# A change to a kernel

A Trainium2 kernel in raw Bass. Each change is traced through the code before it is run; then its result is given, and at the end why.

## The inputs

From the reference program:

~~~python
D_MODEL = 1024
BATCH = 1
SEQ = 512
DEPTH = 2
N_EVEN = (DEPTH + 1) // 2
N_ODD = DEPTH // 2
GLA_HEADS = 4
GLA_DK = 64
GLA_DV = 128
GLA_GATE_RANK = 16
GLA_GATE_TAU = 16.0
GLA_CHUNK = 64
DSA_HEADS = 4
DSA_HEAD_DIM = 128
IDX_HEADS = 8
IDX_DIM = 64
DSA_TOPK = 256
POOL_WINDOWS = (2, 4, 8, 16)
POOL_GROUPS = 4
POOL_CH = 128
SB_HEADS = 4
SB_HEAD_DIM = 128
BLOCK_Q = 128
ROPE_THETA = 10000.0
NORM_EPS = 1e-6
D_FF = ((8 * D_MODEL + 3 * 256 - 1) // (3 * 256)) * 256
AB_SPLITS = (GLA_HEADS * GLA_DK, GLA_HEADS * GLA_DK, GLA_HEADS * GLA_DV, GLA_GATE_RANK,
             GLA_HEADS * GLA_DV,
             DSA_HEADS * DSA_HEAD_DIM, DSA_HEADS * DSA_HEAD_DIM, DSA_HEADS * DSA_HEAD_DIM,
             IDX_HEADS * IDX_DIM, IDX_DIM, IDX_HEADS)
AB_IN = sum(AB_SPLITS)
D_MIX_AB = GLA_HEADS * GLA_DV + DSA_HEADS * DSA_HEAD_DIM
CD_SPLITS = (POOL_GROUPS * POOL_CH, SB_HEADS * SB_HEAD_DIM, SB_HEADS * SB_HEAD_DIM,
             SB_HEADS * SB_HEAD_DIM)
def setup_inputs(seed=0):
    out = dict(first_inputs(seed))
    for name, value in second_inputs(seed + 1).items():
        if name != "x":
            out[name + "_2"] = value
    return out
def setup_inputs(seed=0):
    import zlib
    import numpy as np
    out = dict(_drawn_inputs(seed))
    spreads = {}
    factors = {'gla_gate_b': 8.0,
     'gla_out_norm': 2.89,
     'dsa_q_norm': 8.0,
     'dsa_k_norm': 8.0,
     'sb_q_norm': 6.277,
     'sb_k_norm': 6.545,
     'diff_lambda_2': 6.458,
     'diff_subln_w_2': 7.854,
     'norm2_w_2': 3.494,
     'final_norm_w_2': 2.838}
    for name, (base, spread) in spreads.items():
        noise = np.random.default_rng([zlib.crc32(name.encode()), seed]).standard_normal(out[name].shape)
        drawn = base * np.exp(spread * noise) if base else spread * noise
        out[name] = __import__('jax').numpy.asarray(drawn.astype(out[name].dtype))
    for name, factor in factors.items():
        out[name] = (out[name] * factor).astype(out[name].dtype)
    return out
~~~

## The kernel

This version passes the check below. Parts that the changes do not touch are left out, as marked.

~~~python
import numpy as np
from contextlib import ExitStack
import concourse.bass as bass
from concourse import mybir
F32 = mybir.dt.float32
F32R = mybir.dt.float32r
I32 = mybir.dt.int32
ALU = mybir.AluOpType
ACT = mybir.ActivationFunctionType
AX = mybir.AxisListType.X
P = 128
D = 1024
KC = D // P
S = 512
NT = S // P
META = 16
SM = S + META
UNIT = 1024
RING = 4
DEPTH = 2
D_FF = 2816
FF = D_FF // P
FFU = 3
# ... lines 24 to 29 left out
TOPK = 128
RH, RDV = 4, 256
# ... lines 32 to 41 left out
    at = 0
# ... lines 43 to 55 left out
ADA_FIRST = 2 * D // S
ADA_REST = 6
ADA_LATE = FF // 2 - 1
ADA_LAST = DEPTH * 6 * D // S - ADA_FIRST - ADA_REST - ADA_LATE
assert ADA_LAST == NT
# ... lines 61 to 67 left out
LATE_TILES = [*(("qk", t) for t in (0, 4, 1, 5, 2, 6, 3, 7)), *(("gr", t) for t in range(4))]
QK_TILES = [t for name, t in LATE_TILES if name == "qk"]
ATT_AT, GO_AT, GO_SUM_AT = (9, 13, 17, 20), (11, 15, 19, 23), (12, 16, 20, 24)
KV_AT = (3, 5)
REST_SUM_AT = (9, 13, 17, 21)
STEPS = [(i, hd) for hd in range(DH) for i in range(NT)]
SCORES_AT, TRANSPOSES_AT, OUTPUTS_AT = 8, 10, 11
# ... lines 75 to 85 stand in the diff
def build(nc, A, plan):
    ctx = ExitStack()
    with ctx:
        def sb(name, shape, dt=F32):
            return ctx.enter_context(nc.sbuf_tensor(name, shape, dt))
        sems = {}
        def sem(name):
            if name not in sems:
                sems[name] = ctx.enter_context(nc.semaphore(name))
            return sems[name]
        filled = [sem(f"filled{s}") for s in range(RING)]
        emptied = [sem(f"emptied{s}") for s in range(RING)]
        upper_made = [sem(f"upper_made{s}") for s in range(RING)]
        lower_made = [sem(f"lower_made{s}") for s in range(RING)]
        full = [sem(f"full{b}") for b in range(8)]
        drained = [sem(f"drained{b}") for b in range(8)]
        ring_at = -(-nc.sbuf_base // 32) * 32
        ring = sb("ring", [P, RING, UNIT])
# ... lines 104 to 117 left out
        rs = sb("rs", [P, 2, S])
# ... lines 119 to 123 left out
        ps = ctx.enter_context(nc.psum_tensor("ps", [P, 8, S], F32))
# ... lines 125 to 133 left out
        AFTER_UPPERS = KC * SM + RING * UNIT
# ... lines 135 to 145 left out
        TEMP, BIAS = (5, 7), (4, 7)
# ... lines 147 to 165 left out
        eps_col, one_col = small[:, 0:1], small[:, 1:2]
        neg_lam, subln_s, sbq_s = small[:, 2:3], small[:, 3:4], small[:, 4:5]
        lam_e = small[:, 6:8]
        L0, at0 = area(AFTER_UPPERS, ("tabs", 4, S), ("qk", 8, S), ("gk", 2, S), ("gq", 2, S), ("gr", 4, S), ("gv", NT, S),
                       ("dv", NT, S), ("idx", 5, S), ("iw", 4, IH), ("keep1", 2 * P), ("top", 16), ("dec", 2, NCH),
                       ("stat", 4, 4), ("att", 4, P))
        G, _ = area(at0, ("gb", 2, S), ("gL", 2, S), ("eb", 2, S), ("QD", 2, S), ("KD", 2, S),
                    ("st", 2, NCH, P), ("ada_acc", S), ("ada_w", 2, S))
        T, _ = area(at0, ("P", 2, S), ("PT", 2, S))
# ... lines 175 to 183 left out
        QD, KD = G["QD"], G["KD"]
# ... lines 185 to 196 left out
        def mix_halves(k):
            return mix_half[:, MIX_HI[k], :], mix_half[:, 4 + (k + DH if k < GH else k - GH), :]
        L1, _ = area(AFTER_UPPERS, ("qk", 8, S), ("sv", NT, S), ("gap1", 2, S), ("L", 4, S), ("nl", 4, S), ("pool", 4, S),
# ... lines 200 to 206 left out
        def cd_halves(k):
            return (cd_half[:, 26 + k, :], cd_half[:, 22 + k, :]) if k < 4 else (cd_half[:, k, :], cd_half[:, k - 4, :])
        RET, atd = area(AFTER_UPPERS, ("rg", 8, S), ("rq", 4, S), ("rk", 4, SM), ("dq", 8, S), ("dk", 8, SM),
                        ("rv", NT, D), ("rvm", D), ("dist", SM))
        R2, _ = area(atd, ("decay", RH, SM), ("sT", 2, S))
# ... lines 212 to 231 left out
        CV_U = flat[:, 4 * SM + 16:6 * SM + 16].rearrange("p (a b) -> p a b", b=SM)
        spill = nc.dram_tensor("spill", (P, KC, S), F32).ap()
        uses = {}
        last_tile = {}
# ... lines 236 to 244 stand in the diff
                eng.wait_ge(full[b], full_count[name])
            return b
        def was_drained(eng, name, i=None):
            b, k = uses[name]
            eng.wait_ge(drained[b], k + 1 if i is None else i + (k + 1))
        def x_chunk(eng, st, k):
            b, use = uses[(st, "y", k % 4)]
            eng.wait_ge(drained[b], use + k // 4 + 1)
        block = ctx.enter_context(nc.Block())
        units = []
        state = {"u": 0}
        nuse = [0] * 8
        nfull = [0] * 8
        @block.tensor
        def _(pe):
            def claim(b, name, unit_ends=False):
                if nuse[b]:
                    pe.wait_ge(drained[b], nuse[b])
                uses[name] = (b, nuse[b])
                nuse[b] += 1
                if not unit_ends:
                    nfull[b] += 1
                    full_count[name] = nfull[b]
# ... lines 268 to 271 left out
            def unit():
                u = state["u"]
                state["u"] += 1
                pe.wait_ge(lower_made[u % RING], u // RING + 1)
                return u % RING
            def products(out, s, k, hi, lo, start, stop):
                upper, lower = uppers[:, s, k * P:(k + 1) * P], lowers[:, s, k * P:(k + 1) * P]
                pe.matmul(out, upper, hi, start=start, stop=False)
                pe.matmul(out, upper, lo, start=False, stop=False)
                return pe.matmul(out, lower, hi, start=False, stop=stop)
            def stream(name, first, count):
                units.append((name, first, count))
# ... lines 284 to 287 left out
            def fm_tile(name, b, rhs, st=None, halfway=None):
# ... lines 289 to 297 left out
                mm.then_inc(emptied[s], 1)
# ... lines 299 to 304 left out
            def raw_tile(st, n, b, s, raw, shifted):
# ... lines 306 to 323 left out
                mm.then_inc(emptied[s], 1)
# ... lines 325 to 332 left out
            def wide_tile(name, b, st=None):
# ... lines 334 to 344 left out
                mm.then_inc(emptied[s], 1)
# ... lines 346 to 385 left out
            def sb_part(h):
                if h in SB_AT:
                    sb_scores(SB_AT.index(h))
                if h - 2 in SB_AT:
                    hd = SB_AT.index(h - 2)
                    sb_after(hd, (3, 2), 7)
                    sb_after(hd, (1,), 1 if hd < 2 else 7)
                if h - 3 in SB_AT:
                    sb_after(SB_AT.index(h - 3), (0,), 7)
                if h in SB_OUT_AT:
                    sb_outputs(SB_OUT_AT.index(h))
                if h - 3 in POOL_AT:
                    pool_map(POOL_AT.index(h - 3))
# ... lines 399 to 431 stand in the diff
                        between(2 * j)
                    s = unit()
                    for kk in range(2):
# ... lines 435 to 439 left out
                        tokens = [(first + i, i, ps[:, first + i, :], slice(off + i * P, off + (i + 1) * P)) for i in range(NT)]
# ... lines 441 to 448 left out
                    mm.then_inc(emptied[s], 1)
                with_unit(*[(name, i) for i in (*range(NT), *(["m"] if meta is not None else []))])
            def column_sum(name, b, src, sem_in, count, n=S):
                claim(b, name)
                pe.wait_ge(sem_in, count)
                pe.matmul(ps[:, b, 0:n], ones[:, :], src, start=True, stop=True).then_inc(full[b], 1)
            loop = {}
            def ring_loop(n_iter, per_iter):
                assert per_iter % RING == 0
                base = state["u"]
                state["u"] += n_iter * per_iter
                loop.update(base=base, step=per_iter // RING)
                def slot(i, n):
                    u = base + n
                    pe.wait_ge(lower_made[u % RING], i * (per_iter // RING) + (u // RING + 1))
                    return u % RING
                return slot
            def bank_loop(n_iter, banks, names, per_result=1):
                base = {}
                for n, (b, name) in enumerate(zip(banks, names)):
                    uses[name] = (b, nuse[b])
                    u = loop["base"] + (n + 1) * per_result - 1
                    by_unit[name] = (emptied[u % RING], u // RING + 1, loop["step"])
                    base[b] = nuse[b]
                    nuse[b] += n_iter
                def take(i, b):
                    pe.wait_ge(drained[b], i + base[b])
                return take
# ... lines 477 to 524 left out
            def ffn(st, layer):
                stream(f"w1_{layer}", 0, 2 * FF)
                slot = ring_loop(FF // 2, 4)
                take = bank_loop(FF // 2, range(4), [(st, "up", q) for q in range(4)])
                for q in range(4):
# ... lines 530 to 536 stand in the diff
                        s = slot(i, q)
                        for k in range(KC):
                            if q == 0:
                                normed(st, k)
# ... lines 541 to 546 stand in the diff
                    pe.wait_ge(sem("meta_squared"), 1)
                    for k in range(KC):
                        mm = pe.matmul(ps[:, 6, 0:META], ones[:, :], sq[:, 0, k * META:(k + 1) * META],
                                       start=k == 0, stop=k == KC - 1)
                    mm.then_inc(full[6], 1)
                stream(f"w2_{layer}", 0, KC * FFU)
                slot = ring_loop(2, 4 * FFU)
                last_tile[st] = loop["base"] + (KC - 1) * FFU
                hidden = {FF - 2: (drained[1], nuse[1]), FF - 1: (drained[3], nuse[3])}
                take = bank_loop(2, range(4), [(st, "y", q) for q in range(4)], FFU)
                def down_tile(i, q):
                    take(i, q)
                    for f in range(FF):
                        if f % 8 == 0:
                            s = slot(i, FFU * q + f // 8)
                        if q == 0 and f in hidden:
                            pe.wait_ge(*hidden[f])
                        mm = products(ps[:, q, :], s, f % 8, hid[:, 0, f, :], hid[:, 1, f, :],
                                      f == 0, f == FF - 1)
                        if f % 8 == 7:
                            mm.then_inc(emptied[s], 1)
                    mm.then_inc(emptied[s], 1)
# ... lines 569 to 573 left out
                                claim(7, "late2", True)
                            ada_sum("last", n - 1, C("chunk_carry"), ps[:, 7, (n - 1) * NT:n * NT])
                else:
                    with pe.Fori(0, 2) as i:
# ... lines 578 to 604 stand in the diff
                take = bank_loop(2, range(4), [(st, "y", q) for q in range(4)])
                with pe.Fori(0, 2) as i:
                    for q in range(4):
                        take(i, q)
                        s = slot(i, q)
                        for k in range(KC):
                            if q == 0:
                                pe.wait_ge(sem(st + "_split"), k + 1)
                            mm = products(ps[:, q, :], s, k, *src(k), k == 0, k == KC - 1)
                        mm.then_inc(emptied[s], 1)
# ... lines 615 to 618 left out
            def first_pair():
                stream("ab", 0, 1)
                stream("ab", 17, 1)
                late = 3
# ... lines 623 to 625 left out
                claim(b12, ("qk", 12), True)
                s = unit()
                with_unit("misc")
                for n in range(KC + late):
                    if n < KC:
# ... lines 631 to 635 left out
                        if n == KC - 1:
                            mm.then_inc(emptied[s], 1)
# ... lines 638 to 642 left out
                mm.then_inc(emptied[s12], 1)
# ... lines 644 to 675 left out
                    fm_tile(("qk", t), next_bank(), x_halves,
                            halfway=(lambda: idx_swap(TURN_ORDER[n - 1])) if n > 1 else gate_in)
# ... lines 678 to 700 left out
            def states(p):
                was_drained(pe, ("gv", NT - 1))
                was_drained(pe, ("kdT", p))
                for n in range(NCH - 1):
# ... lines 705 to 707 left out
                    for hh in range(2):
                        head = 2 * p + hh
# ... lines 710 to 764 left out
            def late_part(h):
# ... lines 766 to 774 left out
                if h in GO_SUM_AT:
                    head = GO_SUM_AT.index(h)
# ... lines 777 to 875 left out
            def branch(st, src, uname, src_done):
                stream(uname, 0, 2 * KC)
                slot = ring_loop(KC // 2, 4)
                take = bank_loop(KC // 2, range(4), [(st, "b", q) for q in range(4)])
# ... lines 880 to 943 left out
            def conv_piece(t, what):
# ... lines 945 to 958 left out
                else:
                    with_unit((name, t, half))
                    mm.then_inc(emptied[s], 1)
# ... lines 962 to 982 left out
            for half in range(2):
                st = f"f2{half}"
                stream("up2", half * HALF2, HALF2)
                slot = ring_loop(HALF2 // 4, 4)
                take = bank_loop(HALF2 // 4, range(4), [(st, "up", q) for q in range(4)])
# ... lines 988 to 991 left out
                with pe.Fori(1 - half, HALF2 // 4) as i:
                    for q in range(4):
                        take(i, q)
                        s = slot(i, q)
                        for k in range(KC):
                            mm = products(ps[:, q, :], s, k, x_hi[:, k, :], x_lo[:, k, :], k == 0, k == KC - 1)
                        mm.then_inc(emptied[s], 1)
                stream("down2", half * KC * 2, KC * 2)
                slot = ring_loop(2, 8)
                hidden = {HALF2 - 4 + b: (drained[b], nuse[b]) for b in range(4)}
                take = bank_loop(2, range(4), [(st, "y", q) for q in range(4)], 2)
                with pe.Fori(0, 2) as i:
                    for q in range(4):
                        take(i, q)
                        for f in range(HALF2):
                            if f % 8 == 0:
                                s = slot(i, 2 * q + f // 8)
                            if q == 0 and f in hidden:
                                pe.wait_ge(*hidden[f])
                            mm = products(ps[:, q, :], s, f % 8, hid2[:, 0, f, :], hid2[:, 1, f, :],
                                          f == 0, f == HALF2 - 1)
                            if f % 8 == 7:
                                mm.then_inc(emptied[s], 1)
# ... lines 1015 to 1022 stand in the diff
        def _(sp):
# ... lines 1024 to 1038 stand in the diff
            sp.wait_ge(sem("stored"), 16 * KC)
        @block.scalar
        def _(act):
            chain = [0]
            def link(ins):
                chain[0] += 1
                ins.then_inc(sem("act_chain"), 1)
                act.wait_ge(sem("act_chain"), chain[0])
            def f(out, in_, func, **kw):
                return act.activation(out, in_, func, **kw)
            def drain(ins, b):
                return ins.then_inc(drained[b], 1)
            def drain_link(ins, name):
                drain(ins, uses[name][0])
                was_drained(act, name)
            act.dma_start(vecs[:, :], A["vecs"]).then_inc(sem("vecs_loaded"), 16)
            act.dma_start(L0["qk"][:, 0, :].bitcast(I32), A["positions"].partition_broadcast(P)).then_inc(sem("pos_loaded"), 16)
# ... lines 1056 to 1060 left out
            f(cond[:, :], V("c", 0, KC), ACT.Silu).then_inc(sem("cond_ready"), 1)
            def tables():
                act.preload_act_table_set("natural_log_exp_and_others")
            def rstd(out, name, count, done):
                b = ready(act, name)
                drain_link(f(out, ps[:, b, 0:out.shape[-1]], ACT.Ln, scale=1.0 / count, bias=eps_col), name)
                f(out, out, ACT.Exp, scale=-0.5).then_inc(done, 1)
# ... lines 1068 to 1074 left out
            def scale(st, k, weight):
# ... lines 1076 to 1080 left out
                f(ps[:, TEMP[k % 2], :], xres[:, k, :], ACT.Copy, scale=weight[:, k:k + 1]).then_inc(sem("x_scaled"), 1)
            def root(st):
                b = ready(act, (st, "ss"))
                link(f(tail_rs, ps[:, b, :], ACT.Ln, scale=1.0 / D, bias=eps_col))
                f(ps[:, b, :], tail_rs, ACT.Exp, scale=-0.5).then_inc(sem("x_root"), 1)
                f(tail_rs, tail_rs, ACT.Exp, scale=-0.5).then_inc(sem("x_root"), 1)
            def late_load(unit, m):
                act.dma_start(late_w[m][:, :, :], A["ada_late"][unit, :, :, :]).then_inc(sem(f"late_filled{m}"), 16)
# ... lines 1089 to 1103 left out
            def ffn_pass(st, i, late=0):
                for p in range(2):
# ... lines 1106 to 1110 left out
                    else:
                        b = ready(act, g, i)
                        act.wait_ge(drained[uses[u][0]], i + uses[u][1])
                        drain(f(gate[:, p, :], ps[:, b, :], ACT.Silu), b)
# ... lines 1115 to 1118 left out
            def last_load(unit):
                act.dma_start(last_w[unit % 2], A["ada_late"][ADA_LATE * ADA_UNITS + unit, :, :, :])\
                    .then_inc(sem(f"last_filled{unit % 2}"), 16)
# ... lines 1122 to 1136 left out
            for n, width in enumerate(("128", "64")):
# ... lines 1138 to 1141 left out
                f(sine, sine, ACT.Sin, scale=C("sign")[:, n:n + 1]).then_inc(sem("rope_tables"), 2)
            tables()
            root("n0")
            for g in range(2):
                b = ready(act, ("ada_row", g))
                drain(f(first_row[g], ps[0:1, b, :], ACT.Copy), b)
            for k in range(KC):
# ... lines 1149 to 1152 left out
                f(x_hi[:, k, :], ps[:, FIRST_H[k % 2], :], ACT.Identity, bias=mod[:, k:k + 1]).then_inc(sem("first_upper"), 1)
# ... lines 1154 to 1156 left out
            drain(f(glow[0:GRANK + IH, :], ps[0:GRANK + IH, b, :], ACT.Copy), b)
            def idx_copy(n):
                t = TURN_ORDER[n]
                b = ready(act, ("qk", t))
                f(L0["idx"][:, t - 8, :], ps[:, b, :], ACT.Copy).then_inc(sem("idx_copied"), 1)
            idx_copy(0)
            for p in range(2):
                b = ready(act, ("gz", p))
                f(G["gL"][:, p, :], ps[:, b, :], ACT.Abs, bias=V("gate_b", p)).then_inc(sem("gz_abs"), 1)
# ... lines 1166 to 1168 left out
            for p in range(2):
                act.wait_ge(sem("gz_abs"), p + 1)
                link(f(G["gL"][:, p, :], G["gL"][:, p, :], ACT.Exp, scale=-1.0))
                f(G["gL"][:, p, :], G["gL"][:, p, :], ACT.Ln, bias=one_col).then_inc(sem("gate_ln"), 1)
            def gla_exps(p):
# ... lines 1174 to 1178 left out
                f(G["eb"][:, p, :], G["eb"][:, p, :], ACT.Exp, scale=-1.0 / 16.0).then_inc(sem("gla_exps"), 1)
# ... lines 1180 to 1188 left out
            def token_out(name):
                for i in range(NT):
                    b = ready(act, (name, i))
                    drain(f(L0[name][:, i, :], ps[:, b, :], ACT.Copy), b)
# ... lines 1193 to 1204 left out
            def qk_square(x):
                b = ready(act, ("qk", QK_TILES[x]))
                if x:
                    ready(act, ("qk_ss", QK_TILES[x - 1]))
                f(sq[:, 0, :], ps[:, b, :], ACT.Square).then_inc(sem("qk_squared"), 1)
            def qk_rstd(x):
                if x:
                    was_drained(act, ("qk", QK_TILES[x - 1]))
                rstd(rs[:, 0, :], ("qk_ss", QK_TILES[x]), P, sem("qk_rs"))
            def gla_square(head):
                b = ready(act, ("go", head))
                ready(act, ("dsa_s", NT * head + NT - 1))
                if head:
                    ready(act, ("go_ss", head - 1))
                o = mixed(head)
                drain_link(f(o, ps[:, b, :], ACT.Copy), ("go", head))
                f(sq[:, 1, :], o, ACT.Square).then_inc(sem("go_squared"), 1)
            def gla_rstd(head):
# ... lines 1223 to 1231 stand in the diff
                f(T["P"][:, n % 2, 0:w], T["P"][:, n % 2, 0:w], ACT.Exp, bias=L0["stat"][:, n % 2, 0:1],
                  accum_out=L0["stat"][:, n % 2, 1:2]).then_inc(sem("dsa_exp"), 1)
            def dsa_pt(n):
                w = (STEPS[n][0] + 1) * P
# ... lines 1236 to 1238 left out
                drain(f(T["PT"][:, n % 2, 0:w], ps[:, b, 0:w], ACT.Copy), b)
            def dsa_out(n):
                i, hd = STEPS[n]
                b = ready(act, ("dsa_o", n))
                drain(f(mixed(GH + hd)[:, i * P:(i + 1) * P], ps[:, b, 0:P], ACT.Copy), b)
            for h in range(LATE_ENDS):
                if 0 <= h - OUTPUTS_AT < len(STEPS):
                    dsa_out(h - OUTPUTS_AT)
                if h == 0:
                    token_out("dv")
                    for p in range(2):
                        b = ready(act, ("kdT", p))
                        drain(f(kd_tm[:, :, p * P:(p + 1) * P], ps[:, b, :].rearrange("p (i c) -> p i c", c=P), ACT.Copy), b)
                if h % 2 == 0 and 0 <= h // 2 - 1 < len(LATE_TILES):
                    name, t = LATE_TILES[h // 2 - 1]
# ... lines 1254 to 1261 stand in the diff
                    dsa_pt(h - TRANSPOSES_AT)
                if 0 <= h - SCORES_AT < len(STEPS):
                    dsa_exp(h - SCORES_AT)
                if h in GO_SUM_AT:
                    gla_rstd(GO_SUM_AT.index(h))
                if h % 2 and 0 <= h // 2 - 1 < len(QK_TILES):
                    qk_rstd(h // 2 - 1)
                if h in REST_SUM_AT:
# ... lines 1270 to 1279 stand in the diff
            root("f0")
            ffn("f0")
            def late_scales(st, y, weight):
# ... lines 1283 to 1291 left out
                for k in range(KC - 1):
                    scale(st, k, weight)
                square(st, y, KC - 1)
                scale(st, KC - 1, weight)
            tables()
# ... lines 1297 to 1302 left out
            for t in range(4):
                act.wait_ge(sem("u_scaled"), t + 1)
                b = uses[("u", t)][0]
                drain(f(L1["u"][:, t, META:SM], ps[:, b, :], ACT.Identity, bias=first_bias[:, t:t + 1]), b)
# ... lines 1307 to 1311 left out
            def sqk_rstd(x):
                if x >= 2:
                    was_drained(act, ("sqk", SQK_TILES[x - 2]))
                rstd(rs[:, x % 2, :], ("sqk_ss", SQK_TILES[x]), P, sem("sqk_rs"))
# ... lines 1316 to 1318 left out
            def sb_log(hd):
# ... lines 1320 to 1325 left out
                for j in reversed(range(NT)):
# ... lines 1327 to 1330 left out
                    f(L1["L"][:, j, 0:w], L1["L"][:, j, 0:w], ACT.Ln, bias=one_col).then_inc(sem("sb_ln"), 1)
            def sb_exps(hd, tiles, name):
                was_drained(act, ("aft", hd, name))
                for j in tiles:
# ... lines 1335 to 1337 left out
                    f(L1["w"][:, j, 0:w], L1["lb"][:, j, 0:w], ACT.Exp).then_inc(sem("sb_e"), 1)
            for h in range(SB_ENDS):
                if h - 3 in POOL_AT:
                    g = POOL_AT.index(h - 3)
                    b = ready(act, ("py", g))
                    drain(f(cd_mixed(g), ps[:, b, :], ACT.Copy, scale=V("pool_scale", g)), b)
                if h % 2 == 0 and h // 2 - 1 in SQK_SLOTS:
                    sqk_square(SQK_SLOTS.index(h // 2 - 1))
                if h == 12:
                    for i in range(NT):
                        b = ready(act, ("sv", i))
                        drain(f(L1["sv"][:, i, :], ps[:, b, :], ACT.Copy), b)
# ... lines 1350 to 1357 left out
                if h in SB_OUT_AT:
                    hd = SB_OUT_AT.index(h)
                    b = ready(act, ("so", hd))
                    drain(f(cd_mixed(4 + hd), ps[:, b, :], ACT.Copy), b)
# ... lines 1362 to 1435 left out
            def diff_exp(n):
                w = META + (n % NT + 1) * P
                act.wait_ge(sem("diff_max"), n + 1)
                for m in range(2):
                    ins = f(F2["L"][:, n % 2, m, 0:w], F2["L"][:, n % 2, m, 0:w], ACT.Exp, scale=-1.0,
                            bias=F2["stat"][:, n % 2, m:m + 1], accum_out=F2["stat"][:, n % 2, 2 + m:3 + m])
# ... lines 1442 to 1525 left out
        def _(pool):
# ... lines 1527 to 1543 left out
        def _(dve):
            chain = [0]
            def link(ins):
                chain[0] += 1
                ins.then_inc(sem("dve_chain"), 1)
                dve.wait_ge(sem("dve_chain"), chain[0])
            def drain(ins, b):
                return ins.then_inc(drained[b], 1)
            def drain_link(ins, name):
                drain(ins, uses[name][0])
                was_drained(dve, name)
            tt, stt, ts = dve.tensor_tensor, dve.scalar_tensor_tensor, dve.tensor_scalar
# ... lines 1556 to 1572 left out
                tt(x_lo[:, k, :], v, x_hi[:, k, :].bitcast(F32), ALU.subtract).then_inc(sem(st + "_split"), 1)
# ... lines 1574 to 1647 left out
            def bias_sum(st, p):
                name = (st, "bias", p)
                columns = ps[:, BIAS[p], 0:4].rearrange("p (a b) -> p a b", b=2)
# ... lines 1651 to 1701 left out
            def first_pass(st, late):
                layer = 0 if st == "f0" else 1
                shift = M(layer, 3, 0, KC)
                def pair(p):
                    gname, uname = (st, "up", 2 * p), (st, "up", 2 * p + 1)
# ... lines 1707 to 1789 left out
                    link(dve.tensor_copy(pos, L0["qk"][:, 0, :].bitcast(I32)))
# ... lines 1791 to 1821 left out
                tile, swapped = ps[:, uses[("qk", t)][0], :], ps[:, b, :]
# ... lines 1823 to 1833 left out
            def gla_diffs(p):
# ... lines 1835 to 1841 left out
                tt(KD[:, p, :].rearrange("p (n c) -> p n c", c=GCH),
                   b3[:, :, GCH - 1:GCH].broadcast_to((P, NCH, GCH)), b3, ALU.subtract).then_inc(sem("gla_diffs"), 1)
# ... lines 1844 to 1857 left out
            def index_add(n):
# ... lines 1859 to 1869 left out
                drain_link(ins, ("rel", n))
# ... lines 1871 to 1882 left out
            def gla_in(v):
# ... lines 1884 to 1889 left out
                drain(stt(L0[name][:, p, :], tile, sc, e, ALU.mult, ALU.mult), b)
            rounds = [(i, r) for i in range(1, NT) for r in range(TOPK // 8)]
            for m in range(2 * (4 + 4 + 4)):
# ... lines 1893 to 1901 left out
                if m >= REL_FIRST + 4:
                    for i, r in rounds[3 * (m - REL_FIRST - 4):3 * (m - REL_FIRST - 3)]:
                        topk_rounds(i, (r,))
            def kv_scan(p):
                for n in range(NCH - 1):
# ... lines 1907 to 1909 left out
                        ins = dve.tensor_copy(G["st"][:, p, 1, :], kv)
                    else:
                        ins = stt(G["st"][:, p, n + 1, :], G["st"][:, p, n, :], L0["dec"][:, p, n:n + 1], kv,
                                  ALU.mult, ALU.add)
                    if n >= NCH - 3:
                        drain_link(ins, ("kv", p, n % 2))
                    else:
                        link(ins)
            def gla_mask(head):
                b = ready(dve, ("att", head))
                if head:
                    ready(dve, ("go", head - 1))
                for i in range(NT):
                    ins = dve.copy_predicated(L0["att"][:, i, :], C("gla_mask").bitcast(I32), ps[:, b, i * P:(i + 1) * P])
                drain(ins, b)
            def gla_norm(head):
# ... lines 1926 to 1933 stand in the diff
                mix_split(head)
            def mix_split(k):
                hi, lo = mix_halves(k)
                link(dve.tensor_copy(hi, mixed(k)))
                tt(lo, mixed(k), hi.bitcast(F32), ALU.subtract).then_inc(sem("m0_split"), 1)
            def dsa_front(n):
# ... lines 1940 to 1944 left out
                drain_link(stt(T["P"][:, n % 2, 0:w], ps[:, b, 0:w], HEAD_SCALE, KEEP[i][:, 0:w],
# ... lines 1946 to 1954 left out
            def qk_scale(x):
                t = QK_TILES[x]
                dve.wait_ge(sem("qk_rs"), x + 1)
                b = uses[("qk", t)][0]
                drain(stt(L0["qk"][:, t, :], ps[:, b, :], V("dsa_q" if t < 4 else "dsa_k"), rs[:, 0, :], ALU.mult, ALU.mult), b)
            for h in range(LATE_ENDS + 1):
                if h % 2 and 0 <= h // 2 - 2 < len(QK_TILES):
# ... lines 1962 to 1971 left out
                    gla_norm(GO_SUM_AT.index(h - 1))
                if 2 * ADA_UNITS <= 2 * ADA_UNITS + h - REST_AT < ADA_REST * ADA_UNITS:
                    rest_unit(2 * ADA_UNITS + h - REST_AT)
# ... lines 1975 to 1980 stand in the diff
                if h % 2 and 0 <= h // 2 - 1 < len(QK_TILES):
                    qk_scale(h // 2 - 1)
            was_drained(dve, ("ada", ADA_REST - 1))
# ... lines 1984 to 1986 left out
            residual("m0", "f0", 0, 2, raw=lambda k: (raw_hi[:, k, :], raw_lo[:, k, :]))
            ffn("f0")
            dve.wait_ge(sem("late_sum_free"), ADA_LATE + 1)
            first = (ADA_FIRST + ADA_REST) * NT
            drain_link(tt(mod[:, first:first + ADA_LATE * NT], ps[:, 7, 0:ADA_LATE * NT], V("ada_b", first, ADA_LATE * NT), ALU.add), "late")
# ... lines 1992 to 2007 left out
            def sqk_scale(x):
# ... lines 2009 to 2011 left out
                drain(stt(L1["qk"][:, t, :], ps[:, b, :], sbq_s if t < 4 else V("sb_k"), rs[:, x % 2, :], ALU.mult, ALU.mult), b)
            def pool_window(g):
# ... lines 2014 to 2026 left out
                tt(out[:, 0:16], out[:, 0:16], u[:, META:META + 16], ALU.subtract).then_inc(sem("pooled"), 1)
            def cd_split(k):
                hi, lo = cd_halves(k)
                link(dve.tensor_copy(hi, cd_mixed(k)))
                tt(lo, cd_mixed(k), hi.bitcast(F32), ALU.subtract).then_inc(sem("m1_split"), 1)
# ... lines 2032 to 2190 left out
            def diff_combine(n):
                w = META + (n % NT + 1) * P
                L = F2["L"][:, n % 2, :, :]
# ... lines 2194 to 2293 left out
def kernel(**a):
# ... lines 2295 to 2346 left out
    n_units = N_UNITS
    A = {k: nc.dram_tensor(f"in_{k}", v.shape, mybir.dt.from_np(v.dtype), kind="ExternalInput").ap()
         for k, v in arrays.items()}
    A["stream"] = nc.dram_tensor("in_stream", (n_units, P, UNIT), F32, kind="ExternalInput").ap()
    A["out"] = nc.dram_tensor("out_0", (P, KC, S), F32, kind="ExternalOutput").ap()
# ... lines 2352 to 2359 left out
~~~

## The check

Each version is built for the chip and then run in the instruction-level simulator with its race detector on. The run must end, and the outputs must be finite and agree with the reference within bounds. A version can fail by a data race, a semaphore race, a deadlock, NaN or inf, wrong values, a read of memory that it has not written, or a refusal by the build. The simulator fills memory that was never written with NaN and refuses most reads of bytes that still belong to an earlier tile.

## Change 1, to the kernel above

~~~diff
--- before.py
+++ after.py
@@ -75,11 +75,11 @@
 REST_AT = 4
 LATE_ENDS = OUTPUTS_AT + NT * DH
 MIX_ORDER = (4, 5, 0, 1, 6, 2, 3, 7)
-MIX_EARLY = 5
+MIX_EARLY = 6
 SQK_TILES = (0, 4, 1, 5, 2, 6, 3, 7)
 SQK_SLOTS = (0, 1, 6, 7, 8, 9, 10, 11)
-SB_AT = (12, 18, 22, 26)
-SB_OUT_AT = (16, 22, 26, 30)
+SB_AT = (13, 18, 22, 26)
+SB_OUT_AT = (17, 22, 26, 30)
 POOL_AT = (4, 6, 8, 10)
 SB_ENDS = 32
 N_UNITS = (ADA_FIRST * ADA_UNITS + 30 + KC + 16 + KC + 2 * (2 * FF + KC * FFU) + 72 + 3 * 2 * KC + KC + FF2 + KC * FF2 // 8)
@@ -236,9 +236,13 @@
         shift_uses = {"f0": 1, "n1": 2, "f1": 3}
         full_count = {}
         by_unit = {}
+        by_pass = {}
+        gathered = {}
         def ready(eng, name, i=None):
             b, k = uses[name]
-            if name in by_unit:
+            if name in by_pass:
+                eng.wait_ge(*by_pass[name][i])
+            elif name in by_unit:
                 read, n, step = by_unit[name]
                 eng.wait_ge(read, n if i is None else i * step + n)
             else:
@@ -399,33 +403,59 @@
                 if h % 2 and (h - 3) // 2 in SQK_SLOTS:
                     sqk_sum(SQK_SLOTS.index((h - 3) // 2))
             def second_mix_out():
-                stream("cd_out", 0, KC)
-                slot = ring_loop(2, 4)
-                take = bank_loop(2, range(4), [("m1", "y", q) for q in range(4)])
-                def chunks(i, q, order):
-                    for k in order:
-                        if i == 0:
-                            pe.wait_ge(sem("m1_split"), k + 1)
-                        mm = products(ps[:, q, :], (loop["base"] + q) % RING, k, *cd_halves(k), k == 0, k == KC - 1)
-                    return mm
+                units_of, take = out_units("m1", "cd_out", lambda unit: unit[:, 6:8, :])
                 for n, q in enumerate((1, 2, 0, 3)):
                     sb_part(24 + n)
                     take(0, q)
-                    slot(0, q)
-                    chunks(0, q, range(4))
+                    out_chunks("m1", q, slot_of(units_of[q]), range(4), cd_halves)
                 for n in range(2):
                     sb_part(28 + n)
                     for q in (2 * n, 2 * n + 1):
-                        chunks(0, q, range(4, 6))
+                        out_chunks("m1", q, slot_of(units_of[q]), range(4, 6), cd_halves).then_inc(emptied[units_of[q] % RING], 1)
                 sb_part(30)
-                for q in range(4):
-                    chunks(0, q, range(6, 7))
-                for q in range(4):
-                    chunks(0, q, range(7, 8)).then_inc(emptied[(loop["base"] + q) % RING], 1)
+                last_chunks("m1", range(6, 8), cd_halves)
                 for q in range(4):
                     take(1, q)
-                    s = slot(1, q)
-                    chunks(1, q, range(KC)).then_inc(emptied[s], 1)
+                    out_chunks("m1", q, unit(), range(KC), cd_halves).then_inc(emptied[(state["u"] - 1) % RING], 1)
+            def slot_of(u):
+                pe.wait_ge(lower_made[u % RING], u // RING + 1)
+                return u % RING
+            def out_units(st, uname, columns):
+                base = state["u"]
+                stream(uname, 0, NT)
+                gathered[base + NT] = (len_units() - NT, columns)
+                stream(uname, NT, NT)
+                state["u"] += NT + 1
+                first = {}
+                for q in range(4):
+                    name = (st, "y", q)
+                    uses[name] = (q, nuse[q])
+                    u = base + NT + 1 + q
+                    g = base + NT
+                    by_pass[name] = [(sem(st + "_first_y"), q + 1) if q < 3 else (emptied[g % RING], g // RING + 1),
+                                     (emptied[u % RING], u // RING + 1)]
+                    first[q] = nuse[q]
+                    nuse[q] += 2
+                def take(i, q):
+                    pe.wait_ge(drained[q], first[q] + i)
+                state["u"] = base + NT
+                return [base + q for q in range(NT)], take
+            def out_chunks(st, q, s, order, halves, chunk=lambda n: n):
+                for n in order:
+                    pe.wait_ge(sem(st + "_split"), n + 1)
+                    k = chunk(n)
+                    mm = products(ps[:, q, :], s, k, *halves(k), n == 0, n == KC - 1)
+                return mm
+            def last_chunks(st, order, halves, chunk=lambda n: n):
+                s = unit()
+                for x, n in enumerate(order):
+                    pe.wait_ge(sem(st + "_split"), n + 1)
+                    for q in range(4):
+                        mm = products(ps[:, q, :], s, 2 * q + x, *halves(chunk(n)), False, n == KC - 1)
+                        if n == KC - 1:
+                            mm.then_inc(sem(st + "_first_y") if q < 3 else emptied[s], 1)
+            def len_units():
+                return sum(count for _, _, count in units)
             def tm_group(name, off, meta=None, first=4, between=None):
                 for j in range(4):
                     if between is not None:
@@ -530,7 +560,9 @@
                     take(0, q)
                     raw_tile(st, q, q, slot(0, q), lambda k: (raw_hi[:, k, :], raw_lo[:, k, :]), True)
                 if layer == 0:
-                    claim(7, "late", True)
+                    late_bank = nuse[7]
+                    uses["late"] = (7, late_bank)
+                    nuse[7] += 1
                 with pe.Fori(1, FF // 2) as i:
                     for q in range(4):
                         take(i, q)
@@ -541,6 +573,7 @@
                             mm = products(ps[:, q, :], s, k, x_hi[:, k, :], x_lo[:, k, :], k == 0, k == KC - 1)
                         mm.then_inc(emptied[s], 1)
                     if layer == 0:
+                        pe.wait_ge(drained[7], late_bank)
                         late_sum(i - 1)
                 if layer == 1:
                     claim(6, "meta_ss")
@@ -578,27 +611,20 @@
                         for q in range(4):
                             down_tile(i, q)
             def first_mix_out():
-                stream("ab_out", 0, KC)
-                slot = ring_loop(2, 4)
-                take = bank_loop(2, range(4), [("m0", "y", q) for q in range(4)])
-                def chunks(i, q, order):
-                    for n in order:
-                        if i == 0:
-                            pe.wait_ge(sem("m0_split"), n + 1)
-                        k = MIX_ORDER[n]
-                        mm = products(ps[:, q, :], (loop["base"] + q) % RING, k, *mix_halves(k), n == 0, n == KC - 1)
-                    return mm
+                units_of, take = out_units("m0", "ab_out", lambda unit: unit[:, 3::4, :])
+                order = lambda n: MIX_ORDER[n]
                 for q in range(4):
                     late_part(2 * len(LATE_TILES) + q)
                     take(0, q)
-                    slot(0, q)
-                    chunks(0, q, range(MIX_EARLY))
-                for q in range(4):
-                    chunks(0, q, range(MIX_EARLY, KC)).then_inc(emptied[(loop["base"] + q) % RING], 1)
+                    out_chunks("m0", q, slot_of(units_of[q]), range(MIX_EARLY - 1), mix_halves, order)
+                    for p in {2: (0, 1, 2), 3: (3,)}.get(q, ()):
+                        out_chunks("m0", p, units_of[p] % RING, (MIX_EARLY - 1,), mix_halves, order)\
+                            .then_inc(emptied[units_of[p] % RING], 1)
+                last_chunks("m0", range(MIX_EARLY, KC), mix_halves, order)
                 for q in range(4):
                     take(1, q)
-                    s = slot(1, q)
-                    chunks(1, q, range(KC)).then_inc(emptied[s], 1)
+                    out_chunks("m0", q, unit(), range(KC), mix_halves, order)\
+                        .then_inc(emptied[(state["u"] - 1) % RING], 1)
             def mix_out(st, name, src):
                 stream(name, 0, KC)
                 slot = ring_loop(2, 4)
@@ -1015,8 +1041,9 @@
             square_sum("nf")
         n_units = sum(c for _, _, c in units)
         n_first = ADA_FIRST * ADA_UNITS
-        n_ring = n_units - n_first
-        assert n_units == N_UNITS and n_ring == state["u"], (n_units, state["u"])
+        ring_at_unit = n_first
+        n_ring = n_units - ring_at_unit + len(gathered)
+        assert n_units == N_UNITS and n_ring == state["u"], (n_units, n_ring, state["u"])
         stream_dram = A["stream"]
         plan.extend(units)
         @block.sync
@@ -1024,15 +1051,41 @@
             for n in range(n_first):
                 by = "rows" if n % ADA_FIRST >= 2 else "sums"
                 sp.dma_start(first_w[n], stream_dram[n, :, :]).then_inc(sem(f"first_{by}_filled{n // ADA_FIRST}"), 16)
-            for s in range(RING):
-                sp.dma_start(ring[:, s, :], stream_dram[n_first + s, :, :]).then_inc(filled[s], 16)
-            with sp.Fori(1, n_ring // RING) as i:
-                for s in range(RING):
-                    sp.wait_ge(emptied[s], i)
-                    sp.dma_start(ring[:, s, :], stream_dram[i * RING + (n_first + s), :, :]).then_inc(filled[s], 16)
-            for s in range(n_ring % RING):
-                sp.wait_ge(emptied[s], n_ring // RING)
-                sp.dma_start(ring[:, s, :], stream_dram[n_units - n_ring % RING + s, :, :]).then_inc(filled[s], 16)
+            def fill(u, at):
+                s = u % RING
+                if u >= RING:
+                    sp.wait_ge(emptied[s], u // RING)
+                sp.dma_start(ring[:, s, :], stream_dram[at, :, :]).then_inc(filled[s], 16)
+            def gather(n, u):
+                s = u % RING
+                at, columns = gathered[u]
+                sp.wait_ge(emptied[s], u // RING)
+                for q in range(4):
+                    if q == 3:
+                        sp.wait_ge(sem("gathered"), 48 * (n + 1))
+                    out = ring[:, s, q * 2 * P:(q + 1) * 2 * P].rearrange("p (k c) -> p k c", c=P)
+                    of = columns(stream_dram[at + q, :, :].rearrange("p (k c) -> p k c", c=P))
+                    sp.dma_start(out, of).then_inc(filled[s] if q == 3 else sem("gathered"), 16)
+            def fill_all(u, end, at):
+                while u < end and (u < RING or u % RING):
+                    fill(u, at)
+                    u, at = u + 1, at + 1
+                rounds = (end - u) // RING
+                if rounds:
+                    with sp.Fori(u // RING, u // RING + rounds) as i:
+                        for s in range(RING):
+                            sp.wait_ge(emptied[s], i)
+                            sp.dma_start(ring[:, s, :], stream_dram[i * RING + (at - u + s), :, :]).then_inc(filled[s], 16)
+                    u, at = u + rounds * RING, at + rounds * RING
+                while u < end:
+                    fill(u, at)
+                    u, at = u + 1, at + 1
+            u = 0
+            for n, g in enumerate(sorted(gathered)):
+                fill_all(u, g, ring_at_unit + u - n)
+                gather(n, g)
+                u = g + 1
+            fill_all(u, n_ring, ring_at_unit + u - len(gathered))
             for k in range(KC):
                 sp.wait_ge(sem("x_out"), k + 1)
                 sp.dma_start(A["out"][:, k, :], hbuf[:, k, 0:S]).then_inc(sem("stored"), 16)
@@ -1223,9 +1276,16 @@
                 if head:
                     act.wait_ge(sem("gla_normed"), head)
                 rstd(rs[:, 1, :], ("go_ss", head), P, sem("go_rs"))
-            def gate_silu(t):
-                was_drained(act, ("gr", t))
-                f(L0["gr"][:, t, :], L0["gr"][:, t, :], ACT.Silu).then_inc(sem("gla_gate"), 1)
+            def gate_log(t):
+                v = rs[:, 0, :]
+                b = ready(act, ("gr", t))
+                was_drained(act, ("gr", t - 1) if t else ("qk", QK_TILES[-1]))
+                link(f(v, ps[:, b, :], ACT.Abs))
+                link(f(v, v, ACT.Exp, scale=-1.0))
+                f(v, v, ACT.Ln, bias=one_col).then_inc(sem("gr_log"), 1)
+            def gate_sigmoid(t):
+                act.wait_ge(sem("gr_sum"), t + 1)
+                f(rs[:, 0, :], rs[:, 0, :], ACT.Exp).then_inc(sem("gla_gate"), 1)
             def dsa_exp(n):
                 w = (STEPS[n][0] + 1) * P
                 act.wait_ge(sem("dsa_max"), n + 1)
@@ -1254,8 +1314,9 @@
                     if name == "qk":
                         qk_square(h // 2 - 1)
                     else:
-                        b = ready(act, (name, t))
-                        drain(f(L0["gr"][:, t, :], ps[:, b, :], ACT.Copy), b)
+                        gate_log(t)
+                elif h % 2 and 0 <= h // 2 - 1 - len(QK_TILES) < 4:
+                    gate_sigmoid(h // 2 - 1 - len(QK_TILES))
                 if h in GO_AT:
                     gla_square(GO_AT.index(h))
                 if 0 <= h - TRANSPOSES_AT < len(STEPS):
@@ -1270,10 +1331,6 @@
                     rest_out(2 + REST_SUM_AT.index(h))
                 if h > REST_AT:
                     rest_load(10 + h - REST_AT - 1)
-                if h in (20, 24):
-                    for t in range((h - 20) // 2, (h - 20) // 2 + 2):
-                        gate_silu(t)
-                    tables()
             for k in range(KC):
                 square("f0", "m0", k)
                 scale("f0", k, coef)
@@ -1926,8 +1983,14 @@
                 dve.wait_ge(sem("go_rs"), head + 1)
                 o = mixed(head)
                 stt(o, o, V("gla_out"), rs[:, 1, :], ALU.mult, ALU.mult).then_inc(sem("gla_normed"), 1)
+            def gate_sum(t):
+                v = rs[:, 0, :]
+                dve.wait_ge(sem("gr_log"), t + 1)
+                stt(v, ps[:, uses[("gr", t)][0], :], 0.0, v, ALU.min, ALU.subtract).then_inc(sem("gr_sum"), 1)
+            def gate_out(t):
+                dve.wait_ge(sem("gla_gate"), t + 1)
+                drain_link(tt(L0["gr"][:, t, :], ps[:, uses[("gr", t)][0], :], rs[:, 0, :], ALU.mult), ("gr", t))
             def gla_out(head):
-                dve.wait_ge(sem("gla_gate"), head + 1)
                 dve.wait_ge(sem("gla_normed"), head + 1)
                 o = mixed(head)
                 link(tt(o, o, L0["gr"][:, head, :], ALU.mult))
@@ -1975,6 +2038,9 @@
                 if h - OUTPUTS_AT >= NT and (h - OUTPUTS_AT) % NT == 0:
                     was_drained(dve, ("dsa_o", h - OUTPUTS_AT - 1))
                     mix_split(GH + (h - OUTPUTS_AT) // NT - 1)
+                t = h // 2 - 1 - len(QK_TILES)
+                if 0 <= t < 4:
+                    (gate_out if h % 2 else gate_sum)(t)
                 if h in (21, 25):
                     for head in range((h - 21) // 2, (h - 21) // 2 + 2):
                         gla_out(head)
~~~

### Trace

1. Hunks in order.
- Constants: `MIX_EARLY` 5 to 6; `SB_AT[0]` 12 to 13; `SB_OUT_AT[0]` 16 to 17.
- `ready` gains a `by_pass` table, indexed by pass.
- `second_mix_out` and `first_mix_out` use `out_units`, `out_chunks` and `last_chunks`: four ring units, one gathered unit, four more; PSUM banks 0 to 3; new semaphores `m0_first_y` and `m1_first_y`.
- `ffn`: the bank 7 claim becomes a bare count, with its wait moved into the loop.
- Sync queue: `fill`, `gather`, `fill_all`; semaphore `gathered`; `n_ring` grows by `len(gathered)`.
- ACT: `gate_silu` and the copy out of `gr` become `gate_log` and `gate_sigmoid`, on `rs[:, 0, :]`, with `gr_log`; the `tables()` call at 20 and 24 goes.
- DVE: `gate_sum` and `gate_out`, with `gr_sum`; `gla_out` loses its `gla_gate` wait.

2. Ring numbering. With base B, the first pass reads units B..B+3, `last_chunks` takes B+4 and the second pass B+5..B+8. `state["u"]` is set back to B+4, then five `unit()` calls leave B+9. The stream gained 8 units, so each output product adds one ring unit; two of them give `+ len(gathered)`. The assert balances.

3. DRAM indices. `gathered[base + NT] = (len_units() - NT, columns)` is taken after the first `stream(uname, 0, NT)`, so it is the stream index of unit B. `fill_all` starts at `ring_at_unit + u - n`. After the first gather u = B+5 with one subtracted, giving n_first + B + 4, the fifth output unit. Inside Fori the index is `i * RING + (at - u + s)`, and `at - u` is constant. Units 0 to 3 go without a wait; u = 4 enters the loop with i = 1 and waits for `emptied` 1. At an unaligned restart, `fill` waits for u // RING until u % 4 is 0. All three agree.

4. Is the gathered slot free and published whole? Slot B % 4 is reused by B+4, and the wait is `emptied[s]` at (B+4)//4, which is the increment for unit B. In the first mix that increment comes at p = 0 of chunk 5, in the second at chunks 4 and 5, both before `last_chunks`. Three pieces raise `gathered` by 16 each, and the queue waits for 48*(n+1), the full sum, so partial DMA counts cannot pass it. That matters because the Trainium skill's DMA page says completion is not FIFO and only the full count means landed. The fourth piece then raises `filled[s]` by 16. Totals 48 and 96 leave no ambiguity.

5. Columns. `3::4` gives chunks 3 and 7, and `MIX_ORDER[6:8]` is (3, 7). The second mix takes `6:8` for chunks 6 and 7. Piece q occupies 256 columns, read as k = 2q + x, so both match. Bank q gets start only at n == 0 and stop at n == 7; each bank holds one open group, so no second start clears another's bits.

6. Pass-completion signals. For q < 3 `first_y` reaches q+1 on the last matmul of bank q; for q = 3 it is `emptied` of B+4 at g//4+1. The tensor engine page says matmuls complete in program order, so each count means its bank is finished. The second pass waits on `drained[q]` at first+1. Readers that pass no `i` would fail on the list; the `residual` and `square` bodies are left out, so this stays unconfirmed.

7. Order of `m0_split`. DVE splits 4 at h=15, 5 at 19, then 0 and 1 at 21, 6 at 23, 2 and 3 at 25, 7 at 27. That is `MIX_ORDER`. PE needs five splits after `late_part(24)`, which DVE's h=23 gives. It needs the sixth only at q=2, after `late_part(26)`, while DVE's h=25 leans on `late_part(25)` at most. `last_chunks` follows `late_part(27)`. No cycle there.

8. Gate arithmetic. |x|, exp(-|x|), ln(1 + .) gives v; `stt` forms min(x,0) - v, the log of the sigmoid; Exp gives the sigmoid; times x is silu. Abs, Exp and Ln are the functions already used for `gL`, so dropping `tables()` loses no needed load. Each DVE instruction has one PSUM input and one SBUF input, within the PSUM rule of at most one.

9. Gate ordering. ACT gate_log at h=18,20,22,24; DVE gate_sum at the same h; ACT sigmoid and DVE gate_out at 19,21,23,25. `rs[:, 0, :]` is released by the last `qk_scale` (DVE h=17), then by each `drain_link` on `("gr", t)`. Inside `gate_log` two `link` calls order ACT's read after write. At h=21 `gate_out(1)` stands before `gla_out(0)` and `gla_out(1)`; at 25 `gate_out(3)` stands before heads 2 and 3. `drain_link` waits for the DVE write, so the removed `gla_gate` wait is covered. ACT and DVE reads of the `gr` bank are separated by `gr_log`, and the next PE write by `drained`.

10. Does the later drain block PE? Tile index 8+t is now drained at DVE h = 19+2t, the same offset as `qk_scale` for a qk tile, so reuse between late tiles keeps its rhythm. The last one deserves more: gr 3 is drained at DVE h=25, which needs `gate_sigmoid(3)`, which ACT issues after `dsa_out(14)`, whose matmul is in `late_part(25)`. PE runs `take(0, 0)` between `late_part(24)` and `late_part(25)`. If gr 3 sat in bank 0 this would be a deadlock; in bank 1, 2 or 3 the take follows `late_part(25)` and is satisfied. The bank choice is left out, so this is a possibility and no finding.

11. `ffn` bank 7. `pe.wait_ge(drained[7], late_bank)` holds the same count as the old claim, and stands directly before `late_sum(i - 1)`, the printed user. `uses["late"]` and `nuse[7]` are as before.

12. SB shift. Head 0 now scores at 13, has (3,2) and (1,) at 15, (0,) at 16 and outputs at 17; head 1 starts at 18. Engines look up positions through `SB_AT.index`. Bank 1 for tile 1 is now claimed at odd h=15, where it was even before. If a half-done projection tile held bank 1 there, PE would wait on itself. The tile banks are left out; nothing printed shows the clash.

13. Weighing. No printed line gives a certain fault. Two of the open dangers are hangs: gr 3's bank at `take(0, 0)`, and bank 1 at h=15. The riskiest new access is the gathered ring slot, closed by `sp.wait_ge(sem("gathered"), 48 * (n + 1))` together with the `emptied` wait. The forecast is a pass, with deadlock the chief alternative.

Verdict before the run: it passes the check (chance of passing: 72 in 100).

### Result

The version passed the check. It also gave the right result on a Trainium2 chip.

## Why change 1 passed

A near version deadlocked:

~~~text
DeadlockException: Deadlock detected!
simulate(): machine quiescent with 18 timeline(s) still parked — deadlock:
  core 0 I-10838: parked on SemWait { wait: SyncWait { sync_type: semaphore, id: 102, ant_name: Some("filled2"), wait_mode: sem_ge_reg, wait_value: None, wait_reg: Some("Pool_tmp_10825") }, receive_overhead_ns: 35 }
  core 0 I-11753: parked on SemWait { wait: SyncWait { sync_type: semaphore, id: 208, ant_name: Some("gla_gate"), wait_mode: sem_ge_imm, wait_value: Some(4), wait_reg: None }, receive_overhead_ns: 7 }
[cut]
~~~

From that version to this one:

~~~diff
--- before.py
+++ after.py
@@ -613,13 +613,16 @@
             def first_mix_out():
                 units_of, take = out_units("m0", "ab_out", lambda unit: unit[:, 3::4, :])
+                order = lambda n: MIX_ORDER[n]
                 for q in range(4):
                     late_part(2 * len(LATE_TILES) + q)
                     take(0, q)
-                    out_chunks("m0", q, slot_of(units_of[q]), range(MIX_EARLY), mix_halves, lambda n: MIX_ORDER[n])\
-                        .then_inc(emptied[units_of[q] % RING], 1)
-                last_chunks("m0", range(MIX_EARLY, KC), mix_halves, lambda n: MIX_ORDER[n])
+                    out_chunks("m0", q, slot_of(units_of[q]), range(MIX_EARLY - 1), mix_halves, order)
+                    for p in {2: (0, 1, 2), 3: (3,)}.get(q, ()):
+                        out_chunks("m0", p, units_of[p] % RING, (MIX_EARLY - 1,), mix_halves, order)\
+                            .then_inc(emptied[units_of[p] % RING], 1)
+                last_chunks("m0", range(MIX_EARLY, KC), mix_halves, order)
                 for q in range(4):
                     take(1, q)
-                    out_chunks("m0", q, unit(), range(KC), mix_halves, lambda n: MIX_ORDER[n])\
+                    out_chunks("m0", q, unit(), range(KC), mix_halves, order)\
                         .then_inc(emptied[(state["u"] - 1) % RING], 1)
             def mix_out(st, name, src):
@@ -1062,5 +1065,5 @@
                         sp.wait_ge(sem("gathered"), 48 * (n + 1))
                     out = ring[:, s, q * 2 * P:(q + 1) * 2 * P].rearrange("p (k c) -> p k c", c=P)
-                    of = columns(stream_dram[at - NT + q, :, :].rearrange("p (k c) -> p k c", c=P))
+                    of = columns(stream_dram[at + q, :, :].rearrange("p (k c) -> p k c", c=P))
                     sp.dma_start(out, of).then_inc(filled[s] if q == 3 else sem("gathered"), 16)
             def fill_all(u, end, at):
~~~

The easiest place to break was `first_mix_out`, where PE waits on `m0_split` between late parts. DVE makes the splits in the order 4, 5, 0, 1, 6, 2, 3, 7, at h = 15, 19, 21, 21, 23, 25, 25, 27. The sixth comes at h=25, from `gla_out(2)`, and there `gate_out(3)` stands first, waiting for `gla_gate` 4. ACT gives that in `gate_sigmoid(3)` at h=25, after `dsa_out(14)`, which needs PE's `late_part(25)` (the body is left out, so likely).

The near version ran `range(MIX_EARLY)`, six chunks, at q=0, right after `late_part(24)`. PE then waited for a sixth split that needed its own next late part. The message shows the `gla_gate` wait parked at 4. The Pool wait on `filled2` is likely a follower: units not emptied are not refilled. PE's own parked wait is in the cut part.

The passing version asks for only five splits at q=0, by `range(MIX_EARLY - 1)`. The sixth chunk moves to q=2, after `late_part(26)`, for banks 0 to 2, and to q=3 for bank 3, through `{2: (0, 1, 2), 3: (3,)}`. The other changed line, `at - NT + q` to `at + q`, corrects which DRAM units the gather reads; it changes no wait, so it bears on values and not on the deadlock. `last_chunks` needs all eight splits and follows `late_part(27)`. The rule, that a wait must not precede on its queue the work its increment depends on, comes from the code, and the message agrees.

The trace in hindsight. The forecast was right, and step 7 decided it: five splits at q=0, the sixth after `late_part(26)`, "No cycle there". Step 10 names the other half of the near version's cycle, `gate_sigmoid(3)` behind `dsa_out(14)` and `late_part(25)`. 

The result settles the doubts of steps 6, 10 and 12: no reader without a pass index stopped the build, and neither gr 3's bank at `take(0, 0)` nor bank 1 at h=15 hangs. These steps rested on left-out lines, as did step 7's "leans on `late_part(25)` at most". Step 13 named the gathered slot as riskiest, while the near run's deadlock points to the sixth split; the near version's gather also read four units too early, which step 3 checks in the passing version. The chip run was also correct.

To carry over. When a change makes one engine consume more split chunks before its later interleaved parts, find for each count it waits on the loop trip that increments it, and check that no wait on the way there needs a part the engine has not yet issued.
